# A change to a kernel

A Trainium2 kernel in Tile. Each change is traced through the code before it is run; then its result is given, and at the end why.

## The inputs

From the reference program:

~~~python
D_MODEL = 1024
BATCH = 1
SEQ = 512
DEPTH = 1
EPS = 1e-6
D_MIX = D_MODEL
GLA_HEADS = 4
GLA_DK = 64
GLA_DV = 128
GLA_WIDTH = GLA_HEADS * GLA_DV
GLA_QK_WIDTH = GLA_HEADS * GLA_DK
GLA_GATE_RANK = 16
GLA_GATE_NORMALIZER = 16.0
GLA_CHUNK = 64
SSD_HEADS = 8
SSD_HEAD_DIM = 64
SSD_WIDTH = SSD_HEADS * SSD_HEAD_DIM
SSD_GROUPS = 2
SSD_STATE = 64
SSD_CONV = 4
SSD_CHUNK = 128
SSD_BC_WIDTH = SSD_GROUPS * SSD_STATE
SSD_CONV_DIM = SSD_WIDTH + 2 * SSD_BC_WIDTH
IN_SIZES = (GLA_QK_WIDTH, GLA_QK_WIDTH, GLA_WIDTH, GLA_GATE_RANK, GLA_WIDTH,
            SSD_WIDTH, SSD_CONV_DIM, SSD_HEADS)
IN_TOTAL = (2 * GLA_QK_WIDTH + 2 * GLA_WIDTH + GLA_GATE_RANK
            + SSD_WIDTH + SSD_CONV_DIM + SSD_HEADS)
PEER_HEADS = 8
PEER_KEYS = 128
PEER_EXPERTS = PEER_KEYS * PEER_KEYS
PEER_TOPK = 16
PEER_DQ = 256
PEER_HALF = PEER_DQ // 2
PEER_BLOCK = 128
kernel_name = "hybrid_gla_ssd_peer_layer"
_drawn_inputs = setup_inputs
def setup_inputs(seed: int = 0) -> dict:
    key = jax.random.key(seed)
    ks = jax.random.split(key, 24)
    f32 = jnp.float32
    nrm = lambda k, shape, scale: jax.random.normal(k, shape, f32) * scale
    dt0 = jnp.exp(jax.random.uniform(ks[10], (DEPTH, SSD_HEADS), f32,
                                     math.log(1e-3), math.log(1e-1)))
    return {
        "x": jax.random.normal(ks[0], (BATCH, SEQ, D_MODEL), f32),
        "norm_mix_w": 1.0 + nrm(ks[1], (DEPTH, D_MODEL), 0.02),
        "w_in": nrm(ks[2], (DEPTH, D_MODEL, IN_TOTAL), D_MODEL ** -0.5),
        "gla_w_gate2": nrm(ks[3], (DEPTH, GLA_GATE_RANK, GLA_QK_WIDTH), GLA_GATE_RANK ** -0.5),
        "gla_b_gate": nrm(ks[4], (DEPTH, GLA_QK_WIDTH), 0.1),
        "gla_norm_w": 1.0 + nrm(ks[5], (DEPTH, GLA_DV), 0.02),
        "ssd_conv_w": nrm(ks[6], (DEPTH, SSD_CONV, SSD_CONV_DIM), SSD_CONV ** -0.5),
        "ssd_conv_b": nrm(ks[7], (DEPTH, SSD_CONV_DIM), 0.02),
        "ssd_dt_bias": dt0 + jnp.log(-jnp.expm1(-dt0)),
        "ssd_a_log": jnp.log(jax.random.uniform(ks[8], (DEPTH, SSD_HEADS), f32, 1.0, 16.0)),
        "ssd_d": 1.0 + nrm(ks[9], (DEPTH, SSD_HEADS), 0.1),
        "ssd_norm_w": 1.0 + nrm(ks[11], (DEPTH, SSD_WIDTH), 0.02),
        "w_out": nrm(ks[12], (DEPTH, D_MIX, D_MODEL), D_MIX ** -0.5),
        "norm_ffn_w": 1.0 + nrm(ks[13], (DEPTH, D_MODEL), 0.02),
        "peer_w_query": nrm(ks[14], (DEPTH, D_MODEL, PEER_HEADS * PEER_DQ), D_MODEL ** -0.5),
        "peer_sub_keys": nrm(ks[15], (DEPTH, PEER_HEADS, 2, PEER_KEYS, PEER_HALF), PEER_HALF ** -0.5),
        "peer_u": nrm(ks[16], (DEPTH, PEER_EXPERTS, D_MODEL), D_MODEL ** -0.5),
        "peer_v": nrm(ks[17], (DEPTH, PEER_EXPERTS, D_MODEL), PEER_HEADS ** -0.5),
        "norm_final_w": 1.0 + nrm(ks[18], (D_MODEL,), 0.02),
    }
def setup_inputs(seed=0):
    import zlib
    import numpy as np
    out = dict(_drawn_inputs(seed))
    spreads = {}
    factors = {'gla_norm_w': 11.132, 'ssd_norm_w': 8.011, 'norm_ffn_w': 7.854, 'norm_final_w': 8.455}
    for name, (base, spread) in spreads.items():
        noise = np.random.default_rng([zlib.crc32(name.encode()), seed]).standard_normal(out[name].shape)
        drawn = base * np.exp(spread * noise) if base else spread * noise
        out[name] = jnp.asarray(drawn.astype(out[name].dtype))
    for name, factor in factors.items():
        out[name] = (out[name] * factor).astype(out[name].dtype)
    return out
~~~

## The kernel

This version passes the check below. Parts that the changes do not touch are left out, as marked.

~~~python
from contextlib import ExitStack
import concourse.bass as bass
import concourse.tile as tile
from concourse import mybir
from concourse._compat import with_exitstack
F32 = mybir.dt.float32
F32R = mybir.dt.float32r
F16 = mybir.dt.float16
BF = mybir.dt.bfloat16
F8 = mybir.dt.float8e4
I32 = mybir.dt.int32
U32 = mybir.dt.uint32
AF = mybir.ActivationFunctionType
OP = mybir.AluOpType
AX = mybir.AxisListType
D = 1024
L = 512
# ... lines 18 to 26 stand in the diff
    shape = list(ap.shape)
    shape.insert(axis, n)
    ix = tuple([slice(None)] * axis + [None])
    return ap[ix].to_broadcast(shape)
class Stream:
    def __init__(s, y, c, nm, src, nraw):
        s.y, s.c, s.nm, s.src, s.nraw, s.raw, s.parts = y, c, nm, src, nraw, {}, {}
        s.nl = s.ns = 0
        s.first = s.pair()
    def pair(s):
        return [s.c.tile([128, 512], F32R, name=s.nm + x, bufs=3) for x in "hl"]
    def loads(s, upto):
        while s.nl <= min(upto, len(s.src) - 1):
            s.raw[s.nl] = s.c.tile([128, 1024], F32, name=s.nm + "r", bufs=s.nraw)
            s.y.load(s.raw[s.nl], s.src[s.nl])
            s.nl += 1
    def split(s, upto, pool=False):
        while s.ns <= min(upto, 2 * len(s.src) - 1):
            i, k = divmod(s.ns, 2)
            hi, lo = s.pair() if s.ns else s.first
            s.y.split(hi, lo, s.raw[i][:, k * 512:(k + 1) * 512], pool)
            s.parts[s.ns] = hi, lo
            if k:
                s.raw.pop(i)
            s.ns += 1
class Layer:
    def __init__(self, ctx, tc, a, out):
        self.tc, self.nc, self.a, self.out = tc, tc.nc, a, out
# ... lines 55 to 60 stand in the diff
        self.ps = ctx.enter_context(tc.tile_pool(name="ps", bufs=1, space=bass.MemoryType.PSUM))
    def load(self, out, in_):
        return self.nc.sync.dma_start(out, in_)
    def act(self, out, in_, f, **k):
        return self.S.activation(out, in_, f, **k)
    def table(self, name):
        self.S.preload_act_table_set(name)
    def tt(self, out, x, y, op):
        return self.V.tensor_tensor(out, x, y, op=op)
    def stt(self, out, x, s, y, op0, op1, **k):
        return self.V.scalar_tensor_tensor(out, x, s, y, op0=op0, op1=op1, **k)
    def split(self, hi, lo, src, pool=False):
        self.act(hi, src, AF.Copy)
        (self.G if pool else self.V).tensor_tensor(lo, src, hi.bitcast(F32), op=OP.subtract)
    def mm3(self, out, lhi, llo, rhi, rlo, start, stop):
        T = self.T
        T.matmul(out, lhi, rhi, start=start, stop=False)
        T.matmul(out, lhi, rlo, start=False, stop=False)
        T.matmul(out, llo, rhi, start=False, stop=stop)
    def consts(self):
        c, a, V = self.cst, self.a, self.V
        self.ident = c.tile([128, 128], F32, name="ident")
        self.eps = c.tile([128, 1], F32, name="eps")
        V.memset(self.eps, EPS)
        self.mhalf = c.tile([128, 1], F32, name="mhalf")
        V.memset(self.mhalf, -0.5)
    def rstd_tok(self, pool, junk, h, name, dve=False):
        v = pool.tile([128, 4], F32, name=name, bufs=4)
        if dve:
            self.stt(junk, h, 1.0, h, OP.mult, OP.mult, accum_out=v[:, 0:1])
        else:
            self.act(junk, h, AF.Square, accum_out=v[:, 0:1])
        self.V.tensor_scalar(v[:, 1:2], v[:, 0:1], 1.0 / D, EPS, op0=OP.mult, op1=OP.add)
        self.G.tensor_tensor(v[:, 2:3], v[:, 1:2], self.mhalf, op=OP.pow)
        return v[:, 2:3]
    def mixers(self):
        tc, nc, a, V, T, ps = self.tc, self.nc, self.a, self.V, self.T, self.ps
        act, tt, stt, load = self.act, self.tt, self.stt, self.load
# ... lines 99 to 103 left out
        def pt(shape=(128, 512)):
            return ps.tile(list(shape), F32, name="pm", tag="pm", bufs=8)
# ... lines 106 to 109 left out
        def nt():
            return self.keep.tile([128, 8, L], F32R, name="nT", tag="nT", bufs=2)
        blocks = [a["w_in"][b] for b in range(23)] + [a["w_out"][b] for b in range(8)]
        raws, parts = {}, {}
        seen, look = [0, 0], [3, 2]
        def ahead(i, nl=None, ns=None):
            nl, ns = look if nl is None else (nl, ns)
            while seen[0] <= min(i + nl, len(blocks) - 1):
                j = seen[0]
                raws[j] = cr.tile([128, 1024], F32, name="wraw", tag="wraw", bufs=3)
                load(raws[j], blocks[j])
                seen[0] += 1
            while seen[1] <= min(i + ns, len(blocks) - 1):
                j = seen[1]
                parts[j] = b4(F32R), b4(F32R)
                self.split(parts[j][0], parts[j][1], raws.pop(j), j < 2 or 19 <= j < 31)
                seen[1] += 1
        def wblock(i):
# ... lines 128 to 130 left out
            return parts.pop(i)
        xs = []
        for t in range(NT):
            x = b4()
            load(x, a["x"][t])
            xs.append(x)
            if t == 1:
                load(ident, a["c_ident"])
        wmix = c.tile([128, 8], F32, name="wmix")
        load(wmix, a["w_norm_mix"])
        m64 = tp()
        raws[0] = cr.tile([128, 1024], F32, name="wraw", tag="wraw", bufs=3)
        load(raws[0], blocks[0])
        seen[0] = 1
        ahead(0, 2, -1)
        def cload(name, shape, dt=F32):
            t = c.tile(list(shape), dt, name=name)
            load(t, a[name])
            return t
        wg2 = c.tile([48, 256], F32, name="wg2")
        load(wg2[32:48, :], a["w_gate2"])
# ... lines 152 to 176 left out
        def square(t):
            v = c.tile([128, 4], F32, name="rs1", bufs=4)
            if t == 2:
                stt(b4(), xs[t], 1.0, xs[t], OP.mult, OP.mult, accum_out=v[:, 0:1])
            else:
                act(b4(), xs[t], AF.Square, accum_out=v[:, 0:1])
            return v
        def power(v):
            V.tensor_scalar(v[:, 1:2], v[:, 0:1], 1.0 / D, EPS, op0=OP.mult, op1=OP.add)
            self.G.tensor_tensor(v[:, 2:3], v[:, 1:2], self.mhalf, op=OP.pow)
        def scale(t, half, on_act):
            x, r = xs[t][:, half * 512:half * 512 + 512], vs_[t][:, 2:3]
            if on_act:
                act(x, x, AF.Copy, scale=r)
            else:
                V.tensor_scalar(x, x, r, None, op0=OP.mult)
        vs_ = [None] * 4
        vs_[0] = square(0)
        power(vs_[0])
        vs_[1] = square(1)
        scale(0, 0, True)
        scale(0, 1, False)
        power(vs_[1])
        vs_[2] = square(2)
        power(vs_[2])
        scale(1, 0, True)
        scale(1, 1, False)
        vs_[3] = square(3)
        scale(2, 0, False)
        power(vs_[3])
        scale(2, 1, False)
        scale(3, 0, True)
        scale(3, 1, False)
        nTh, nTl = nt(), nt()
        nh, nl = [nTh[:, dc, :] for dc in range(8)], [nTl[:, dc, :] for dc in range(8)]
        px = [pt() for _ in range(8)]
        for t in range(NT):
            for dc in range(8):
                T.transpose(px[dc][:, t * 128:(t + 1) * 128], xs[t][:, dc * 128:(dc + 1) * 128], ident)
        for dc in range(8):
            if dc == 0:
                ahead(0, 3, 0)
            act(nh[dc], px[dc], AF.Copy, scale=wmix[:, dc:dc + 1])
            stt(nl[dc], px[dc], wmix[:, dc:dc + 1], nh[dc].bitcast(F32), OP.mult, OP.subtract)
# ... lines 221 to 229 left out
        for r in (0, 32):
            rows = slice(r, r + 8)
            V.tensor_copy(selH[rows], ident[rows, rows])
            for j in range(4):
                V.tensor_copy(selE[rows, j, :].rearrange("p (g n) -> p g n", g=2),
                              bc(ident[rows, r + j:r + j + 5:4], 2, 64))
# ... lines 236 to 238 left out
        def proj():
            hi, lo = wblock(nblk[0])
            nblk[0] += 1
            p = pt()
            for dc in range(8):
                s = slice(dc * 128, dc * 128 + 128)
# ... lines 245 to 247 left out
        g0 = tp()
# ... lines 249 to 331 left out
        pv = [pt() for _ in range(NT)]
# ... lines 333 to 367 left out
        def gla_b(t):
            ket, at = ket_.pop(t), ATT[t % 2]
            for cc in range(2):
                ch = 2 * t + cc
# ... lines 372 to 374 left out
                st = pt()
# ... lines 376 to 379 left out
                Sn, S = c.tile([128, 2, 128], F32, name="Sg", bufs=4), SP[ch]
# ... lines 381 to 457 left out
        def conv(b):
            p = proj()
            acc = tp()
# ... lines 461 to 513 left out
        def ssd_b(t):
            ts = slice(t * 128, (t + 1) * 128)
            xdt, xdw, bt = XT.pop(t)
            lm, ce, S = LM.pop(t), CE.pop(t), Sd[t]
# ... lines 518 to 549 left out
        def ssd_c(t):
# ... lines 551 to 561 left out
            self.split(m[:, 0], m[:, 1], y)
            MS[t] = m
        WO, PO = [], {}
        def op(t, half, cols=(0, 1)):
            mh, ml = MG[t] if half == 0 else (MS[t][:, 0], MS[t][:, 1])
            for n in cols:
                if half == 0:
                    PO[t, n] = pt()
                ns = slice(n * 512, n * 512 + 512)
# ... lines 571 to 576 left out
        load(wffn, a["w_norm_ffn"].to_broadcast([128, D]))
        h_, rs_ = {}, {}
        def xload(t):
            h_[t] = b4()
            load(h_[t], a["x"][t])
        def hout_a(t):
            h = h_[t]
            for n in range(2):
                ns = slice(n * 512, n * 512 + 512)
                tt(h[:, ns], PO.pop((t, n)), h[:, ns], OP.add)
            rs_[t] = self.rstd_tok(c, b4(), h, "rs2")
        def hout_b(t):
            h = h_.pop(t)
            load(self.hd[t], h)
            n2 = b4()
            stt(n2, h, rs_.pop(t), wffn, OP.mult, OP.mult)
            if t == GT:
                load(self.n2d, n2)
            if t == 0:
                n2h.append(nt())
                n2l.append(nt())
                self.nh = [n2h[0][:, dc, :] for dc in range(8)]
                self.nl = [n2l[0][:, dc, :] for dc in range(8)]
            n2_[t] = n2
# ... lines 601 to 604 left out
        def n2out(t):
            ts = slice(t * 128, (t + 1) * 128)
            n2 = n2_.pop(t)
            for g in range(2):
                p = pt()
                for k in range(4):
                    T.transpose(p[:, k * 128:(k + 1) * 128], n2[:, (4 * g + k) * 128:(4 * g + k + 1) * 128], ident)
                p3 = p.rearrange("p (k n) -> p k n", k=4)
                h, l = n2h[0][:, 4 * g:4 * g + 4, ts], n2l[0][:, 4 * g:4 * g + 4, ts]
                act(h, p3, AF.Copy)
                tt(l, p3, h.bitcast(F32), OP.subtract)
        def wo(n):
            for _ in range(n):
                WO.append(wblock(23 + len(WO)))
# ... lines 619 to 691 left out
        self.us.loads(1)
# ... lines 693 to 695 left out
        self.us.split(2, True)
# ... lines 697 to 699 left out
        self.pre = []
        for e in range(NPU):
            if e == NPU - 1:
                hout(3)
            self.pre.append(pt())
            self.rhs(self.pre[e][:, :TD], slice(0, TD), True)
        n2out(3)
        ctx.close()
    def stream(self):
        a = self.a
        self.right = ExitStack()
        c = self.right.enter_context(self.tc.tile_pool(name="exr", bufs=1, side="right", reuse_waits="tile"))
        src, ne = [a["uT"][e] for e in range(NPU)], NPU
        for b in range(16):
            src.append(a["w_query"][b])
            if b in UQ:
                src.append(a["uT"][ne])
                ne += 1
        src += [a["uT"][e] for e in range(ne, 128)]
        self.us = Stream(self, c, "u", src, 2)
# ... lines 720 to 723 left out
        self.load(self.skT, a["sub_keys"])
    def rhs_part(self, p, cols, pool):
        i, dc = divmod(self.upos, 8)
        k, q = divmod(dc, 4)
        self.upos += 1
        if q == 0:
            self.us.loads(i + 2)
            self.us.split(2 * i + k + 2, pool)
        hi, lo = self.us.parts[2 * i + k]
        s = slice(q * 128, q * 128 + 128)
        self.mm3(p, hi[:, s], lo[:, s], self.nh[dc][:, cols], self.nl[dc][:, cols], dc == 0, dc == 7)
        if q == 3:
            self.us.parts.pop(2 * i + k)
    def rhs(self, p, cols, pool):
        for _ in range(8):
            self.rhs_part(p, cols, pool)
    def experts(self):
        tc, nc, a, V, T, G, ps = self.tc, self.nc, self.a, self.V, self.T, self.G, self.ps
        act, tt, stt, load = self.act, self.tt, self.stt, self.load
# ... lines 743 to 760 stand in the diff
            G.iota(out, pattern=[[step, n]] + [[0, 16]] * (len(out.shape) - 2), base=base, channel_multiplier=0,
                   allow_small_or_imprecise_dtypes=True)
        counts = [(it128, 0, 1), (itc, 0, 1)] + [(itx[:, i:i + 32], i, 1) for i in range(0, 128, 32)]
        tops = kp.tile([128, NT, 16, 16], F32, name="tops")
        topi = kp.tile([128, NT, 16, 16], U32, name="topi")
        qT = {}
        def query(b):
            p = pt()
            self.rhs(p, slice(0, L), True)
            q = kp.tile([128, L], F32, name="qT", bufs=2)
            act(q, p, AF.Copy)
            qT[b] = q
        def scores(b):
            q = qT.pop(b)
            p = pt()
            for t in range(NT):
                T.matmul(p[:, t * 128:(t + 1) * 128], q[:, t * 128:(t + 1) * 128], skT[:, b, :], start=True, stop=True)
            s = kp.tile([128, NT, 128], F32, name="sc", bufs=3)
            act(s, p.rearrange("p (t n) -> p t n", t=NT), AF.Copy)
            self.top16([(tops[:, t, b, :], topi[:, t, b, :], s[:, t, :]) for t in range(NT)])
        bs = kp.tile([128, NT, 8, 16], F32, name="bs")
        bp = kp.tile([128, NT, 8, 16], U32, name="bp")
        tif = kp.tile([128, NT, 8, 2, 16], F16, name="tif")
        CAND = ((0, 1, 16, 0), (1, 3, 8, 16), (4, 4, 4, 40), (8, 8, 1, 56))
        def pairs(h):
            jobs = []
            ca = kp.tile([128, NT, 64], F32, name="ca", bufs=2)
            for a0, n, w, o in CAND:
                tt(ca[:, :, o:o + n * w].rearrange("p t (a b) -> p t a b", b=w),
                   bc(tops[:, :, 2 * h, a0:a0 + n], 3, w), bc(tops[:, :, 2 * h + 1, 0:w], 2, n), OP.add)
            for t in range(NT):
                jobs.append((bs[:, t, h, :], bp[:, t, h, :], ca[:, t]))
            self.top16(jobs)
        itj = kp.tile([128, 16, 16], F16, name="itj")
        counts.append((itj, 0, 1))
        its = kp.tile([128, 16, 16], F16, name="its")
        counts += [(its[:, a0:a0 + n], o, w) for a0, n, w, o in CAND]
        IX, TIE = {}, {}
        CF = []
        def first_keys():
            ti = topi.rearrange("p t (h e) k -> p t h e k", e=2)
            tid = kp.tile([128, NT, 8, 16], F16, name="sc", bufs=3)
# ... lines 803 to 805 left out
            tt(tif[:, :, :, 0, 1:], tid[:, :, :, 1:], tid[:, :, :, :15], OP.subtract)
        def places():
            f = lambda x: x.rearrange("p t h k -> p (t h k)")
            tmp = lambda dt: kp.tile([128, NT * 128], dt, name="sc", bufs=3)
            x, y, m = tmp(F16), tmp(F16), tmp(U32)
            cf = kp.tile([128, 2, NT, 8, 16], F16, name="tops")
            CF.append(cf)
# ... lines 813 to 816 left out
            tt(x, x, y, OP.add)
            V.tensor_scalar(y, cp, 56.0, 3.0, op0=OP.is_ge, op1=OP.mult)
            tt(x, x, y, OP.add)
            V.tensor_scalar(m, x, -1.0, 15.0, op0=OP.mult, op1=OP.add)
            tt(m, m, f(bp), OP.bitwise_and)
            V.tensor_copy(f(cf[:, 1]), m)
        def ties(t):
            x = (kp if t % 2 else self.kr).tile([128, 2, 8, 16, 16], F16, name="k8", tag="k8", bufs=1)
            for e in range(2):
                for g in (slice(0, 4), slice(4, 8)):
                    pieces.append((t, x[:, e, g], bc(tif[:, t, g, e, :], 3, 16)))
            TIE[t] = x
        pieces = []
        PP = (1, 5)
        def piece():
            t, o, i = pieces.pop(0)
            if t < 0:
                self.S.activation(o, i, AF.Copy, saturate=False)
            else:
                act(o, i, AF.Copy)
        def select(t):
            while any(p[0] == t for p in pieces):
# ... lines 839 to 845 stand in the diff
                    tt(oh[:, :, 0:n, :], oh[:, :, 0:n, :], oh[:, :, n:2 * n, :], OP.add)
                tt(ii[:, e], oh[:, :, 0, :], oh[:, :, 1, :], OP.add)
            IX[t] = ii
        def gates0():
            mx = kp.tile([128, NT, 8], F32, name="mxs")
            V.tensor_copy(mx, bs[:, :, :, 0])
            tt(bs, bs, bc(mx, 3, 16), OP.subtract)
        def gates1():
            act(bs, bs, AF.Exp)
        def gates2():
            sm = kp.tile([128, 2, NT, 8], F32, name="sm")
# ... lines 857 to 865 stand in the diff
        def spread(t):
            ii, g = IX.pop(t), bs[:, t]
            p = pt()
            T.transpose(p[:, 0:128], flat(ii[:, 0]), ident)
            T.transpose(p[:, 128:256], flat(ii[:, 1]), ident)
            T.transpose(p[:, 256:384], flat(g), ident)
            act(gs[:, 0, t * 128:(t + 1) * 128], p[:, 256:384], AF.Copy, scale=SC)
            SPR[t] = p
        def spread2(t):
            p = SPR.pop(t)
            s = slice(t * 128, (t + 1) * 128)
            V.tensor_copy(i2s[:, s], p[:, 128:256])
            V.tensor_copy(i1s[:, s], p[:, 0:128])
            stt(gs[:, 1, s], p[:, 256:384], SC, gs[:, 0, s], OP.mult, OP.subtract)
        nu = [NPU]
        up = [None]
        def u_part(i, pool=False):
            e = nu[0]
            if e >= NE:
                return
            if i == 0:
                up[0] = pt()
            self.rhs_part(up[0][:, :TD], tsd, pool or e < RS)
# ... lines 889 to 895 stand in the diff
                for i in range(8):
                    u_part(i)
        for b in range(16):
# ... lines 899 to 905 stand in the diff
                    pairs(b // 2 - 1)
            if b and counts:
                iota(*counts.pop(0))
            if b in UQ:
                u_run(1)
        scores(15)
        first_keys()
# ... lines 913 to 951 stand in the diff
            w = i2s[:, i * 16:(i + 1) * 16]
# ... lines 953 to 959 stand in the diff
            while conv and n > 0:
                a_, m = conv.pop(0)
                for g in (slice(0, 8), slice(8, 16)):
                    pieces.append((-1, a_[:, g], m[:, g]))
# ... lines 964 to 1003 stand in the diff
            if u >= NU:
                return
            if u == 0 and ch:
                V.tensor_scalar(i1s, i1s, -float(CH), None, op0=OP.add)
            EQ[u] = c.tile([128, CH, 16], F16, name="eq", bufs=2)
            tt(EQ[u], bc(i1s[:, u * 16:u * 16 + 16], 1, CH), itc, OP.is_equal)
        def bmul(u, ch=0):
            if u >= NU:
                return
            BT[u] = c.tile([128, 2, CH, 16], F16, name="bb", tag="bb", bufs=2)
            eq, g = EQ.pop(u), gs[:, :, u * 16:u * 16 + 16]
            if ch == NCH - 1 and u % 2:
                for i, eng in ((1, G), (0, V)):
                    eng.tensor_tensor(BT[u][:, i], eq, bc(g[:, i], 1, CH), op=OP.mult)
            else:
                tt(BT[u], bc(eq, 1, 2), bc(g, 2, CH), OP.mult)
        def bprep(ch):
            beq(ch, 0)
            beq(ch, 1)
            bmul(0)
        def gunit(ch, u):
            beq(ch, u + 2)
            bmul(u + 1, ch)
            bb = BT.pop(u)
            p = pt()
            p3 = p.rearrange("p (t k) -> p t k", t=16)
            for t in range(16):
                w = A[u][:, t, :]
                T.matmul(p3[:, t, :], w, bb[:, 0, :, t], start=True, stop=False)
                T.matmul(p3[:, t, :], w, bb[:, 1, :, t], start=False, stop=True)
            lo = (ch * CH) % RS
            n1 = min(CH, RS - lo)
            for s0, k0, n in ((lo, 0, n1), (0, n1, CH - n1)):
                if n:
# ... lines 1038 to 1086 stand in the diff
                    for e in (NE - 2, NE - 1):
                        self.mm3(pv[t][n], HT[e][0][:, s], HT[e][1][:, s], *vs.parts[2 * e + n], False, e == NE - 1)
# ... lines 1089 to 1146 stand in the diff
                while pos and pos[0] <= i:
                    pos.pop(0)
                    todo.pop(0)()
            vs.loads(e + 2)
            if e == NE - 2:
                hprep(e + 1)
# ... lines 1153 to 1158 stand in the diff
            def vgrp(n, t):
# ... lines 1160 to 1201 stand in the diff
        V = self.V
        for ov, oi, src in jobs:
            V.max(ov[:, 0:8], src)
        for ov, oi, src in jobs:
            V.max_index(oi[:, 0:8], ov[:, 0:8], src)
        for ov, oi, src in jobs:
            V.match_replace(src, ov[:, 0:8], src, -3.0e38)
        for ov, oi, src in jobs:
            V.max(ov[:, 8:16], src)
        for ov, oi, src in jobs:
            V.max_index(oi[:, 8:16], ov[:, 8:16], src)
def layout(i):
    import numpy as np
    ca = np.ascontiguousarray
    f = np.float32
    w = i["w_in"][0]
    o = np.cumsum([0, 256, 256, 512, 16, 512, 512, 768, 8])
    q, k, v, gl, go, z, xbc, dt = [w[:, o[j]:o[j + 1]] for j in range(8)]
    b0 = np.zeros((D, 128), f)
    b0[:, 0:8] = dt
    b0[:, 32:48] = gl
# ... lines 1223 to 1226 left out
    blocks = fm(b0) + fm(k) + fm(q) + vb + fm(go) + zb + [xb[5], xb[4]] + xb[:4]
    r = {}
    r["x"] = ca(i["x"].reshape(NT, 128, D))
# ... lines 1230 to 1240 left out
    r["w_out"] = ca(i["w_out"][0].reshape(8, 128, D))
    r["w_norm_ffn"] = ca(i["norm_ffn_w"].reshape(1, D))
    r["w_norm_final"] = ca(i["norm_final_w"].reshape(1, D))
# ... lines 1244 to 1252 left out
    same = (ar[:, None] // 64) == (ar[None, :] // 64)
# ... lines 1254 to 1263 left out
def kernel(**inputs):
# ... lines 1265 to 1270 left out
    for name, arr in data.items():
        arrays[f"in_{name}"] = arr
        a[name] = nc.dram_tensor(f"in_{name}", arr.shape, mybir.dt.from_np(arr.dtype), kind="ExternalInput").ap()
    out = nc.dram_tensor("out_0_dram", (NT, 128, D), F32, kind="ExternalOutput").ap()
# ... lines 1275 to 1277 left out
    return r.results[0]["out_0_dram"].reshape(1, L, D)
~~~

## The check

Each version is built for the chip and then run in the instruction-level simulator with its race detector on. The run must end, and the outputs must be finite and agree with the reference within bounds. A version can fail by a data race, a semaphore race, a deadlock, NaN or inf, wrong values, a read of memory that it has not written, or a refusal by the build. The simulator fills memory that was never written with NaN and refuses most reads of bytes that still belong to an earlier tile. Tile gives a tile its slot at its first write; tiles of one tag take their slots in the order in which the code first writes them, while other ready work may be reordered; a deadlock over slots is found when the kernel is built.

## Change 1, to the kernel above

~~~diff
--- before.py
+++ after.py
@@ -18,9 +18,11 @@
 NT = L // 128
 EPS = 1e-6
 NEG = -1e30
-RING = 36
+RING = 48
 GT = NT - 1
+HT2 = NT - 2
 TD = GT * 128
+TV = HT2 * 128
 NPU = 3
 UQ = (4, 9, 14)
 def bc(ap, axis, n):
@@ -55,6 +57,7 @@
         dr = ctx.enter_context(tc.tile_pool(name="dr", bufs=1, space=bass.MemoryType.DRAM))
         self.hd = [dr.tile([128, D], F32, name=f"hd{t}") for t in range(NT)]
         self.n2d = dr.tile([128, D], F32, name="n2d")
+        self.actd = dr.tile([128, 128 * 128], F32, name="actd")
         self.V, self.S, self.T, self.G = tc.nc.vector, tc.nc.scalar, tc.nc.tensor, tc.nc.gpsimd
         self.keep = ctx.enter_context(tc.tile_pool(name="keep", bufs=1))
         self.cst = ctx.enter_context(tc.tile_pool(name="cst", bufs=1))
@@ -743,18 +746,25 @@
         ident, nh, nl = self.ident, self.nh, self.nl
         ctx = ExitStack()
         c = ctx.enter_context(tc.tile_pool(name="ex", bufs=1, reuse_waits="tile"))
-        NE, CH, RS = 128, 32, RING
+        NE, CH, RS, NG = 128, 32, RING, 5
         tsd = slice(0, TD)
         def pt():
             return ps.tile([128, 512], F32, name="pm", tag="pm", bufs=8)
-        ring = c.tile([128, RS, TD], F32, name="ring")
+        ring = c.tile([128, RS, TV], F32, name="ring")
+        stage = [None]
+        def keep(e, p):
+            act(ring[:, e % RS, :], p[:, :TV], AF.Gelu)
+            if e % 4 == 0:
+                stage[0] = c.tile([128, 4, 128], F32, name="st", bufs=2)
+            act(stage[0][:, e % 4, :], p[:, TV:TD], AF.Gelu)
+            if e % 4 == 3:
+                self.S.dma_start(self.actd[:, (e - 3) * 128:(e + 1) * 128], stage[0].rearrange("p e t -> p (e t)"))
         us = self.us
-        vs = Stream(self, c, "v", [a["v"][e * 128:(e + 1) * 128, :] for e in range(NE)], 2)
         kctx = ExitStack()
         kp = kctx.enter_context(tc.tile_pool(name="tk", bufs=1, reuse_waits="tile"))
         skT = self.skT
         it128 = c.tile([128, 128], F16, name="bb", tag="bb", bufs=2)
-        itx = c.tile([128, 128, 16], F16, name="n2a", tag="n2a", bufs=1)
+        itx = c.tile([128, 128, 16], F16, name="n2b", tag="n2b", bufs=1)
         itc = c.tile([128, CH, 16], F16, name="itc")
         def iota(out, base, step):
             n = out.shape[1]
@@ -839,7 +849,7 @@
                 piece()
             ii = kp.tile([128, 2, 8, 16], F32, name="ii", bufs=2)
             for e in range(2):
-                oh = c.tile([128, 8, 16, 16], F16, name="gat", tag="gat", bufs=3)
+                oh = c.tile([128, 8, 16, 16], F16, name="gat", tag="gat", bufs=NG)
                 tt(oh, bc(CF[0][:, e, t], 2, 16), bc(itj if e else its, 1, 8), OP.is_equal if e else OP.is_ge)
                 tt(oh, oh, TIE[t][:, e], OP.mult)
                 for n in (8, 4, 2):
@@ -857,9 +867,9 @@
             V.tensor_reduce(sm[:, 0], bs, axis=AX.X, op=OP.add)
             V.reciprocal(sm[:, 1], sm[:, 0])
             tt(bs, bs, bc(sm[:, 1], 3, 16), OP.mult)
-        i1s = c.tile([128, TD], F16, name="i1s")
-        i2s = c.tile([128, TD], F16, name="i2s", tag="i2s", bufs=1)
-        gs = c.tile([128, 2, TD], F16, name="gs")
+        i1s = c.tile([128, TV], F16, name="i1s")
+        i2s = c.tile([128, TV], F16, name="i2s")
+        gs = c.tile([128, 2, TV], F16, name="gs")
         SC = float(2 ** 14)
         flat = lambda x: x.rearrange("p h k -> p (h k)")
         SPR = {}
@@ -889,7 +899,7 @@
             if i in PP and pieces and pieces[0][0] >= 0:
                 piece()
             if i == 7:
-                act(ring[:, e % RS, :], up[0][:, :TD], AF.Gelu)
+                keep(e, up[0])
                 nu[0] += 1
         def u_run(n):
             for _ in range(n):
@@ -899,7 +909,7 @@
             query(b)
             if b == 0:
                 for e in range(NPU):
-                    act(ring[:, e, :], self.pre[e][:, :TD], AF.Gelu)
+                    keep(e, self.pre[e])
             if b:
                 scores(b - 1)
                 if b % 2 == 0:
@@ -913,39 +923,100 @@
         pairs(7)
         gates0()
         places()
+        idx = [c.tile([128, 128], I32, name="idx") for _ in range(3)]
+        gt = [c.tile([128, 128], F32, name="gt") for _ in range(2)]
+        tcol = c.tile([128, 1], F32, name="tcol")
+        G.iota(tcol, pattern=[[0, 1]], base=0, channel_multiplier=1, allow_small_or_imprecise_dtypes=True)
+        def rows(t, i):
+            ii = IX[t]
+            stt(idx[i], flat(ii[:, 0]), 128.0, flat(ii[:, 1]), OP.mult, OP.add)
+            V.tensor_copy(gt[i], flat(bs[:, t]))
+        def cells(t):
+            ii = IX[t]
+            f = kp.tile([128, 128], F32, name="sc", bufs=3)
+            V.tensor_scalar(f, flat(ii[:, 0]), 128.0, tcol, op0=OP.mult, op1=OP.add)
+            stt(idx[2], flat(ii[:, 1]), 16384.0, f, OP.mult, OP.add)
+        n2 = c.tile([128, D], F32, name="n2a", tag="n2a", bufs=1)
+        load(n2, self.n2d)
+        dots = [c.tile([128, 128], F32, name="dots") for _ in range(2)]
+        acc = [None, None]
+        plan = [("u", k) for k in range(128)] + [("v", k) for k in range(128)]
+        plan += [("x", k) for k in range(16)]
+        for b0 in range(0, 128, 16):
+            for k in range(b0, b0 + 16):
+                if k + 16 < 128:
+                    plan.append(("x", k + 16))
+                plan.append(("w", k))
+        ng = [0]
+        pend = []
+        IOA = bass.IndirectOffsetOnAxis
+        cells_ = self.actd.rearrange("p (n o) -> (p n) o", o=1)
+        def gather():
+            if ng[0] < len(plan):
+                what, k = plan[ng[0]]
+                ng[0] += 1
+                if what == "x":
+                    G.indirect_dma_start(out=dots[1][:, k:k + 1], out_offset=None, in_=cells_,
+                                         in_offset=IOA(ap=idx[2][:, k:k + 1], axis=0))
+                    return
+                r = c.tile([128, D], F32, name="gat", tag="gat", bufs=NG)
+                G.indirect_dma_start(out=r, out_offset=None, in_=a["u"] if what == "u" else a["v"],
+                                     in_offset=IOA(ap=idx[what == "w"][:, k:k + 1], axis=0))
+                pend.append((what, k, r))
+            if len(pend) > (NG - 1 if ng[0] < len(plan) else 0):
+                use(*pend.pop(0))
+        def use(what, k, r):
+            i = int(what == "w")
+            if what == "u":
+                stt(r, r, 1.0, n2, OP.mult, OP.mult, accum_out=dots[0][:, k:k + 1])
+                if k == 127:
+                    act(dots[0], dots[0], AF.Gelu)
+                    tt(dots[0], dots[0], gt[0], OP.mult)
+                    acc[0] = c.tile([128, D], F32, name="n2a", tag="n2a", bufs=1)
+                    load(acc[0], self.hd[GT])
+            else:
+                if i and k == 0:
+                    acc[1] = c.tile([128, D], F32, name="n2b", tag="n2b", bufs=1)
+                    load(acc[1], self.hd[HT2])
+                if i and k % 16 == 0:
+                    s = slice(k, k + 16)
+                    tt(dots[1][:, s], dots[1][:, s], gt[1][:, s], OP.mult)
+                stt(acc[i], r, dots[i][:, k:k + 1], acc[i], OP.mult, OP.add)
         u_run(2)
+        ties(3)
         ties(0)
-        ties(1)
         u_run(3)
         gates1()
+        select(3)
+        gates2()
+        rows(3, 0)
+        u_run(1)
+        ties(1)
         select(0)
-        gates2()
+        gather()
         u_run(1)
         ties(2)
+        gather()
+        spread(0)
+        gather()
+        select(1)
         u_run(1)
-        select(1)
-        spread(0)
-        u_run(1)
-        ties(3)
+        gather()
+        spread2(0)
+        spread(1)
+        gather()
         select(2)
         u_run(1)
-        spread(1)
+        gather()
+        spread2(1)
+        rows(2, 1)
+        cells(2)
         u_run(1)
-        spread2(0)
-        spread2(1)
-        select(3)
-        u_run(1)
-        spread(2)
-        spread2(2)
-        idx = c.tile([128, 128], I32, name="idx")
-        gt0 = c.tile([128, 128], F32, name="gt0")
-        ii0 = IX[GT]
-        stt(idx, flat(ii0[:, 0]), 128.0, flat(ii0[:, 1]), OP.mult, OP.add)
-        V.tensor_copy(gt0, flat(bs[:, GT]))
         kctx.close()
         self.kright.close()
         ap = ctx.enter_context(tc.tile_pool(name="oneh", bufs=1, reuse_waits="tile"))
-        NU = TD // 16
+        vs = Stream(self, ap, "v", [a["v"][e * 128:(e + 1) * 128, :] for e in range(NE)], 2)
+        NU = TV // 16
         A = [ap.tile([128, 16, 128], F8, name=f"A{i}") for i in range(NU)]
         conv = []
         def onehot(i, direct):
@@ -953,7 +1024,7 @@
             if direct:
                 V.tensor_tensor(A[i], bc(it128, 1, 16), bc(w, 2, 128), op=OP.is_equal, saturate=False)
             else:
-                m = c.tile([128, 128, 16], F16, name="gat", tag="gat", bufs=3)
+                m = c.tile([128, 128, 16], F16, name="gat", tag="gat", bufs=NG)
                 tt(m, itx, bc(w, 1, 128), OP.is_equal)
                 conv.append((A[i], m.rearrange("p k t -> p t k")))
         def convert(n=99):
@@ -964,40 +1035,17 @@
             while pieces and n > 0:
                 piece()
                 n -= 1
-        NA, DIRECT = 24, (1, 3)
+        DIRECT = (1, 3)
         parts, na = 8 * (CH - nu[0]), 0
         for i in range(parts):
-            while na < NA and na * parts < NA * (i + 1):
+            while na < NU and na * parts < NU * (i + 1):
                 onehot(na, na % 5 in DIRECT)
                 na += 1
             u_part(i % 8)
             if i > 23 and i % 8 in (1, 3, 6):
                 convert(1)
-        ng = [0]
-        pend = []
-        def gather():
-            j = ng[0]
-            if j < 256:
-                ng[0] += 1
-                src = a["u"] if j < 128 else a["v"]
-                r = c.tile([128, D], F32, name="gat", tag="gat", bufs=3)
-                k = j % 128
-                G.indirect_dma_start(out=r, out_offset=None, in_=src,
-                                     in_offset=bass.IndirectOffsetOnAxis(ap=idx[:, k:k + 1], axis=0))
-                pend.append((j, r))
-            if len(pend) > (2 if j < 256 else 0):
-                use(*pend.pop(0))
-        def use(j, r):
-            k = j % 128
-            if j < 128:
-                stt(r, r, 1.0, n2, OP.mult, OP.mult, accum_out=dots[:, k:k + 1])
-                if j == 127:
-                    act(gw, dots, AF.Gelu)
-                    tt(gw, gw, gt0, OP.mult)
-                    acc[0] = c.tile([128, D], F32, name="n2a", tag="n2a", bufs=1)
-                    load(acc[0], self.hd[GT])
-            else:
-                stt(acc[0], r, gw[:, k:k + 1], acc[0], OP.mult, OP.add)
+            if i % 5 == 4:
+                gather()
         BT = {}
         EQ = {}
         def beq(ch, u):
@@ -1038,49 +1086,57 @@
                     r = ring[:, s0:s0 + n, u * 16:u * 16 + 16].rearrange("p k t -> p t k")
                     tt(r, p3[:, :, k0:k0 + n], r, OP.mult)
         HT = {}
-        def hprep(e, cols=slice(0, TD)):
+        def hprep(e):
             if e >= NE:
                 return
-            if cols.start == 0:
-                HT[e] = [c.tile([128, TD], F32R, name=n, bufs=2) for n in ("hh", "hl")]
-            hh, hl = HT[e]
-            self.split(hh[:, cols], hl[:, cols], ring[:, e % RS, cols], 2 * CH + CH - W < e < NE - CH)
+            HT[e] = [ap.tile([128, TV], F32R, name=n, bufs=2) for n in ("hh", "hl")]
+            self.split(*HT[e], ring[:, e % RS, :])
         NCH = NE // CH
         W = RS - CH
-        kind = [0 if e % CH >= CH - W and e // CH + 1 < NCH else 1 if e + RS < NE else 2 for e in range(NE)]
-        last = min(kind.count(2), 27)
-        plan = [0]
-        for e in range(NE):
-            n = kind[:e + 1].count(1)
-            m = kind[:e + 1].count(2)
-            plan.append((256 - last) * n // kind.count(1) + min(m, last))
         vs.loads(1)
         bprep(0)
         todo = [i for _ in range(nu[0], RS) for i in range(8)]
         per = len(todo)
         for u in range(NU):
-            if na < NU and u % 2 == 0:
-                onehot(na, False)
-                na += 1
             gunit(0, u)
             while len(todo) > per - (u + 1) * per // NU:
                 u_part(todo.pop(0))
             convert(2)
+            gather()
             if u == NU - 6:
                 vs.split(1, True)
-            if u % 8 == 7:
-                hprep(0, slice(16 * (u - 7), 16 * (u + 1)))
-        n2 = c.tile([128, D], F32, name="n2a", tag="n2a", bufs=1)
-        load(n2, self.n2d)
-        dots = gw = c.tile([128, 128], F32, name="i2s", tag="i2s", bufs=1)
-        acc = [n2]
-        pv = [[pt(), pt()] for _ in range(3)]
+        hprep(0)
+        g0, last = ng[0], NE - RS
+        share = [0]
+        for e in range(last):
+            share.append(share[-1] + (4 if e % CH >= CH - W else 5))
+        plan_ = [g0 + (256 - g0) * x // share[-1] for x in share]
+        rest = NE - 2 - last
+        plan_ += [256 + (len(plan) - 256) * (i + 1) // rest for i in range(rest)]
+        wf = ap.tile([128, D], F32, name="wf")
+        load(wf, a["w_norm_final"].to_broadcast([128, D]))
+        pv = [[pt(), pt()] for _ in range(2)]
         hs = {}
+        rs = {}
+        hf = [slice(0, 512), slice(512, 1024)]
+        nv = lambda: c.tile([128, 4], F32, name="rs3", bufs=4)
+        def mean(v):
+            V.tensor_scalar(v[:, 2:3], v[:, 0:1], 1.0 / D, EPS, op0=OP.mult, op1=OP.add)
+        def power(v):
+            G.tensor_tensor(v[:, 3:4], v[:, 2:3], self.mhalf, op=OP.pow)
+        def gathered(t, h, first):
+            if first:
+                rs[t] = nv()
+                junk = c.tile([128, D], F32, name="gat", tag="gat", bufs=NG)
+                act(junk, h, AF.Square, accum_out=rs[t][:, 0:1])
+                mean(rs[t])
+                power(rs[t])
+            else:
+                stt(h, h, rs[t][:, 3:4], wf, OP.mult, OP.mult)
+                load(self.out[t], h)
         def final():
-            nv = lambda: c.tile([128, 4], F32, name="rs3", bufs=4)
-            hf = [slice(0, 512), slice(512, 1024)]
-            junk = [c.tile([128, D], F32, name="gat", tag="gat", bufs=3), c.tile([128, D], F32, name="vr", bufs=2)]
-            v = [nv() for _ in range(4)]
+            junk = c.tile([128, D], F32, name="gat", tag="gat", bufs=NG)
+            v = [nv() for _ in range(2)]
             def products(t):
                 s = slice(t * 128, t * 128 + 128)
                 for n in range(2):
@@ -1089,58 +1145,40 @@
             def residual(t, n):
                 h = hs[t][:, hf[n]]
                 stt(h, pv[t][n], 1.0 / SC, h, OP.mult, OP.add)
-                square(t, n)
-            def square(t, n):
-                act(junk[t % 2][:, hf[n]], hs[t][:, hf[n]], AF.Square, accum_out=v[t][:, n:n + 1])
+                act(junk[:, hf[n]], h, AF.Square, accum_out=v[t][:, n:n + 1])
             def weight(t, n, eng):
                 eng.tensor_tensor(hs[t][:, hf[n]], hs[t][:, hf[n]], wf[:, hf[n]], op=OP.mult)
-            def mean(t):
+            def mean2(t):
                 V.tensor_scalar(v[t][:, 2:3], v[t][:, 0:1], EPS * D, None, op0=OP.add)
-                V.tensor_scalar(v[t][:, 0:1], v[t][:, 1:2], v[t][:, 2:3], 1.0 / D, op0=OP.add, op1=OP.mult)
-            def power(t):
-                G.tensor_tensor(v[t][:, 3:4], v[t][:, 0:1], self.mhalf, op=OP.pow)
-            def scale(t):
-                stt(hs[t], hs[t], v[t][:, 3:4], wf, OP.mult, OP.mult)
-                load(self.out[t], hs[t])
-            square(3, 0)
-            square(3, 1)
-            mean(3)
-            power(3)
-            for t in range(3):
-                products(t)
+                V.tensor_scalar(v[t][:, 2:3], v[t][:, 1:2], v[t][:, 2:3], 1.0 / D, op0=OP.add, op1=OP.mult)
+            products(0)
+            products(1)
+            gathered(HT2, acc[1], True)
             residual(0, 0)
             residual(0, 1)
-            scale(3)
-            mean(0)
-            power(0)
+            gathered(HT2, acc[1], False)
+            mean2(0)
+            power(v[0])
             residual(1, 0)
             weight(1, 0, G)
             residual(1, 1)
-            weight(1, 1, G)
-            scale(0)
-            mean(1)
-            power(1)
-            residual(2, 0)
-            weight(2, 0, G)
-            residual(2, 1)
-            weight(2, 1, V)
-            act(hs[1], hs[1], AF.Copy, scale=v[1][:, 3:4])
+            weight(1, 1, V)
+            stt(hs[0], hs[0], v[0][:, 3:4], wf, OP.mult, OP.mult)
+            load(self.out[0], hs[0])
+            mean2(1)
+            power(v[1])
+            act(hs[1][:, hf[0]], hs[1][:, hf[0]], AF.Copy, scale=v[1][:, 3:4])
+            V.tensor_scalar(hs[1][:, hf[1]], hs[1][:, hf[1]], v[1][:, 3:4], None, op0=OP.mult)
             load(self.out[1], hs[1])
-            mean(2)
-            power(2)
-            act(hs[2][:, hf[0]], hs[2][:, hf[0]], AF.Copy, scale=v[2][:, 3:4])
-            V.tensor_scalar(hs[2][:, hf[1]], hs[2][:, hf[1]], v[2][:, 3:4], None, op0=OP.mult)
-            load(self.out[2], hs[2])
+        done3 = [0]
         for e in range(NE):
             ch, k = divmod(e, CH)
             win = k >= CH - W and ch + 1 < NCH
-            todo = []
+            todo = [gather] * (plan_[e + 1] - plan_[e]) if e < NE - 2 else []
+            if win:
+                u = k - CH + W
+                todo.insert(len(todo) // 2, lambda u=u, ch=ch: [gunit(ch + 1, x) for x in range(u * NU // W, (u + 1) * NU // W)])
             tail = k == CH - 1
-            if win:
-                i0, i1 = [0, 7, 14, 20, 24][k - CH + W:k - CH + W + 2]
-                todo = [(lambda u=u, ch=ch: gunit(ch + 1, u)) for u in range(i0, i1)]
-            else:
-                todo = [gather] * (plan[e + 1] - plan[e])
             slots = 4 if tail else 7
             pos = [(2 * i + 1) * slots // max(1, 2 * len(todo)) for i in range(len(todo))]
             def fill(i, todo=todo, pos=pos):
@@ -1153,6 +1191,8 @@
                 vs.split(2 * e + 2)
                 vs.pair = us.pair
                 vs.split(2 * e + 3)
+                while pend:
+                    gather()
                 final()
                 break
             hh, hl = HT.pop(e)
@@ -1160,42 +1200,29 @@
                 s = slice(t * 128, t * 128 + 128)
                 vh, vl = vs.parts[2 * e + n]
                 self.mm3(pv[t][n], hh[:, s], hl[:, s], vh, vl, e == 0, e == NE - 1)
-            for i in range(3):
-                vgrp(0, i)
-                if i == 2:
-                    vs.parts.pop(2 * e)
-                    vs.split(2 * e + 2, win)
-                    if not tail:
+            for n in range(2):
+                for i in range(2):
+                    vgrp(n, i)
+                    j = 4 * n + 2 * i
+                    if i == 1:
+                        vs.parts.pop(2 * e + n)
+                        vs.split(2 * e + 2 + n)
+                        if n == 0 and not tail:
+                            hprep(e + 1)
+                    if n == 1 and i == 0 and k == CH - W - 1 and ch + 1 < NCH:
+                        bprep(ch + 1)
+                    for x in (j, j + 1):
+                        u_part(x, win or x < 4)
+                        fill(x)
+                    if n == 1 and i == 0 and tail:
                         hprep(e + 1)
-                u_part(i, win)
-                fill(i)
-            u_part(3, win)
-            for i in range(3):
-                vgrp(1, i)
-                if i == 2:
-                    vs.parts.pop(2 * e + 1)
-                    vs.split(2 * e + 3, win)
-                if i == 0 and k == CH - W - 1 and ch + 1 < NCH:
-                    bprep(ch + 1)
-                u_part(4 + i, win)
-                fill(3 + i)
-                if i == 1 and tail:
-                    hprep(e + 1)
-            u_part(7, win)
-            fill(6)
             if e == NE - 12:
                 for t in (0, 1):
                     hs[t] = us.c.tile([128, D], F32, name="ur", bufs=2)
                     load(hs[t], self.hd[t])
-            if e == NE - 4:
-                while ng[0] < 256 or pend:
-                    gather()
-                vs.loads(NE - 1)
-                wf = c.tile([128, D], F32, name="gat", tag="gat", bufs=3)
-                load(wf, a["w_norm_final"].to_broadcast([128, D]))
-                hs[2] = c.tile([128, D], F32, name="gat", tag="gat", bufs=3)
-                load(hs[2], self.hd[2])
-                hs[3] = acc[0]
+            if e >= NE - RS and done3[0] < 2 and ng[0] > 256 + 40:
+                gathered(GT, acc[0], done3[0] == 0)
+                done3[0] += 1
         self.right.close()
         ctx.close()
     def top16(self, jobs):
~~~

### Trace

1. The diff, in order.
- Constants: RING 36→48, new HT2=2, TV=256. New DRAM tile `actd` [128, 16384] F32.
- `ring` becomes [128, 48, 256]. `keep` sends columns 256:384 through `st` (bufs=2) to `actd`. `vs` leaves pool `c`, `itx` takes tag `n2b`, and `gat` goes to 5 buffers.
- `i1s`, `i2s`, `gs` shrink to 256 tokens.
- New `idx` (3 tiles), `gt` (2), `tcol`, `dots` (2), `rows`, `cells`, a `plan` of gathers, and acc on `n2a`/`n2b`.
- Selection order becomes 3, 0, 1, 2, with gathers woven in.
- `vs`, `HT` and `wf` move to pool `ap`. NU=16, and `onehot` covers 16 units.
- `pv` holds two token tiles. The tail and main loop are rewritten around `gathered`, `final` and `plan_`.

2. Does the larger ring wrap correctly? W = 48-32 = 16. The starts `lo = (ch*CH) % RS` are 0, 32, 16, 0 for ch 0 to 3. At ch=1, n1 = min(32, 16) = 16, so the slots are 32..47 and then 0..15. At ch=2, lo=16 gives n1=32, slots 16..47. `u_part` writes e+48 while e is being consumed, so experts are finished at e = 79. The window at k>=16 covers u*16//16, one unit per trip, 16 in all. The indices agree.

3. Are the `actd` cells addressed right? `keep` puts expert block e at columns e*128..e*128+127 of each partition, for tokens 256..383. Partition is the low key and e the high key. `cells` forms i1*128 + tcol, then adds i2*16384. A row of `actd` is 128*128 = 16384 elements, so the flat cell is i2*16384 + i1*128 + token. For e=127 the store is columns 124*128..128*128. The largest index is 127*16384+127*128+127 = 2097151, exact in fp32 and inside 2097152. The "x" entries start at plan position 256, and `plan_` reaches 256 only at e=79, when `u_part` has written expert 127. The order in the code has the producers first.

4. Does space grow too far? Ring: 48*256*4 = 49152 against 36*384*4 = 55296, so 6144 less. `gat` adds 8192, `st` 4096, `n2b` 4096. `vs` (8192 raw + 12288 halves) and `hh`/`hl` move out of `c` to the region `kp` gives up. Growth in `c` is negative or small, so no refusal follows from these lines.

5. Operands: `G.iota` into `tcol` is SBUF, `V.tensor_scalar` takes `tcol` as a [128,1] fp32 scalar, and GpSimd gathers touch only SBUF and DRAM. `weight(1, 1, V)` is SBUF. `keep` reads PSUM from ScalarE. All fit the Trainium skill's "PSUM — Partial Sum Buffer" page, which bars only GpSimd and DMA from PSUM.

6. How many slots do the new lists get? The lines are `idx = [c.tile([128, 128], I32, name="idx") for _ in range(3)]`, `gt = [... name="gt") for _ in range(2)]` and `dots = [... name="dots") for _ in range(2)]`. Pool `c` is opened with `bufs=1` and none of the three passes `bufs` or a distinct name. Does a shared name mean a shared slot? Elsewhere the name alone keys the slot: `cf` takes the `tops` slot by `name="tops"`, six different variables share `name="sc", bufs=3`, and `rs1` states `bufs=4` for four live tiles. Tiles meant to be apart carry `name=f"A{i}"` or `name=f"hd{t}"`. So idx[0..2] are successive tenants of one 512-byte slot, and likewise gt and dots.

7. When is each tenant written and last read? idx[0] is written in `rows(3, 0)`. It is read by every "u" and "v" gather through `idx[what == "w"]`, which is idx[0] for both, that is 256 gathers. idx[1] is written in `rows(2, 1)`, after six `gather()` calls: one before and one after `ties(2)`, one after `spread(0)`, one before `spread2(0)`, one before `select(2)`, one before `spread2(1)`. So 250 readers of idx[0] still lie ahead when idx[1] wants its slot. Likewise gt[0] is read at k == 127, yet gt[1] is written in the same `rows(2, 1)`.

8. Could the scheduler simply let the 250 gathers go first and write idx[1] late? `rows(2, 1)` reads IX[2] (`ii`) and `bs`, and `cells(2)` reads `ii` and takes an `sc`, all in `kp`. These stay unreleased until the reads are done. `kctx.close()` hands that region to `ap`. The kp tiles visible come to roughly 38 KiB (tops 4, topi 4, qT 4, sc 6, bs 2, bp 2, tif 2, ca 2, ii 2, k8 8, the rest small). `ap` reserves 16 A tiles of 2 KiB plus 20 KiB of `vs`, 4 KiB of `HT` and 4 KiB of `wf`, 60 KiB, so it lands on bs and ii if it starts where kp did; the allocator's exact placement is not printed.

9. Does the chain close? nu is 3+3+2+3+5 = 16, so parts = 128 and `i % 5 == 4` adds 25 gathers; gunit trips add 16. Total 6+25+16 = 47 gathers before the main loop. The other 209 idx[0] gathers take `gat` slots after the onehot `m` tiles of the same tag. Each `m` is released only when `convert` has copied it into an A tile in `ap`. The A, vs or HT tile over `bs`/`ii` waits for `rows(2, 1)`; that waits for idx[0]'s slot; that waits for "v" gather 127; that waits for its turn in `gat`, behind `m` tiles. If instead the covering tile is vs, the `pv` products stall. With gt, gather 127's dot sum is enough to close it. With an A tile over `bs`/`ii`, this is likely a cycle over slots.

10. idx[2] adds another link: `cells(2)` writes it before any "w" gather, while idx[1] is read by "w" gathers, whose `use` multiplies dots[1], which the "x" gathers fill by reading idx[2]. So idx[2] waits on idx[1]'s last reader, gather w 127, and the `gat` slot of that gather needs earlier "w" uses that need dots[1], hence idx[2]. That circle needs no placement in memory at all.

11. Forecast. The chain of step 10 holds on every schedule, since it rests on tag order and data only: idx[2] waits for idx[1]'s release, idx[1]'s readers wait through five `gat` slots for `use("w")`, and that reads dots[1] filled through idx[2]. The build should find it before any value is computed. The index arithmetic and ring wrap otherwise look sound.

Verdict before the run: it deadlocks (chance of passing: 6 in 100).

### Result

The version deadlocked.

~~~text
DeadlockException: Deadlock detected!
Tile idx_3590 (needed by I-4066, InstTensorScalarPtr from kernel.py::74) is waiting for a slot of tag 'idx' (without tag= or offset=, a tile's tag is its name) of pool 'ex' (bufs=1); all of that tag's slots are held by idx_3589.
Tile ur_4228 (needed by I-4229, InstDMACopy from kernel.py::66) is waiting for a slot of tag 'ur' (without tag= or offset=, a tile's tag is its name) of pool 'exr' (bufs=2); all of that tag's slots are held by ur_4135, ur_4179.
Tile uh_4251 (needed by I-4253, InstActivation from kernel.py::68) is waiting for a slot of tag 'uh' (without tag= or offset=, a tile's tag is its name) of pool 'exr' (bufs=3); all of that tag's slots are held by uh_4181, uh_4202, uh_4230.
If the tiles on a line above must be live at the same time, raise bufs= for their tag or give some of them another tag.
  line 1302, in kernel: with tile.TileContext(nc) as tc:
~~~

## Trying a fix

Steps 6 to 9 found this fault. `idx_3590` is `idx[1]`, waiting in `rows(2, 1)` behind `idx_3589`, the table of 256 later gathers, in a one-buffer tag of pool `ex`. The `ur` and `uh` lines are likely consequences. Each table in `idx`, `gt` and `dots` needs its own slot.

~~~diff
--- before.py
+++ after.py
@@ -924,6 +924,6 @@
         gates0()
         places()
-        idx = [c.tile([128, 128], I32, name="idx") for _ in range(3)]
-        gt = [c.tile([128, 128], F32, name="gt") for _ in range(2)]
+        idx = [c.tile([128, 128], I32, name=f"idx{i}") for i in range(3)]
+        gt = [c.tile([128, 128], F32, name=f"gt{i}") for i in range(2)]
         tcol = c.tile([128, 1], F32, name="tcol")
         G.iota(tcol, pattern=[[0, 1]], base=0, channel_multiplier=1, allow_small_or_imprecise_dtypes=True)
@@ -939,5 +939,5 @@
         n2 = c.tile([128, D], F32, name="n2a", tag="n2a", bufs=1)
         load(n2, self.n2d)
-        dots = [c.tile([128, 128], F32, name="dots") for _ in range(2)]
+        dots = [c.tile([128, 128], F32, name=f"dots{i}") for i in range(2)]
         acc = [None, None]
         plan = [("u", k) for k in range(128)] + [("v", k) for k in range(128)]
~~~

With seven separate tags, `rows(2, 1)` and `cells(2)` can write at once, so the reads of `kp` end and `ap` can take its region. The four extra slots cost 2 KiB per partition, while the move of `vs` and `HT` frees more in `c` than that. The remaining risk is a second fault behind the first: the `ur` and `uh` waits may have a cause of their own, or the `gat` tag may close another circle. The printed order suggests neither. Chance of passing: 76 in 100.

The patched version passed the check.

The pass confirms that seven separate tags end the deadlock; the `ur` and `uh` waits went with it. It was not run on a chip. The patch cures the fault for the check and gives up 2 KiB per partition. "256 later gathers" is false: six come before `rows(2, 1)`, so 250 are later. No run tested `gt` or `dots` alone.

## Why change 1 failed

A tile without `tag=` or `offset=` is keyed by its name, and a pool opened with `bufs=1` gives that tag one slot however many tiles a comprehension makes, unless the tiles pass their own `bufs`; the build's message states the naming rule. Before the change `idx` and `gt0` were each a single tile written once, so one slot was enough.

On a chip. The build stops while the instructions are being ordered, so no program exists and nothing reaches a chip.

The trace in hindsight. Step 6 decided it: one tag and one slot for three `idx` tiles, at least two of them live together. The counts of steps 7 and 9 hold: 6 earlier gathers, 250 readers left, 47 gathers before the main loop and 209 after it.

Step 11 rests on the `idx[2]` circle of step 10, which the printed code supports but the message does not report. The message names `idx[1]` behind `idx[0]` and does not show what held back the remaining readers of `idx[0]`.

Steps 8 and 9 guessed where `ap` lies; the results do not show that placement.

To carry over. When several tiles share a tag, as in a list built under one name, compare each later tile's first write with the last read of the tile whose slot it takes. Where that read comes later in the code, the write waits for it, and the build deadlocks if the read itself waits, directly or through other slots, for that write; then give the tag more slots or the tiles separate tags.
